# Modulated hybrid block: bidirectional gated delta scan, banded attention, gated output projection

A Trainium2 kernel in Tile, and a series of changes to it. Each change is traced through the code, then its result is given.

The kernel normalises and modulates 2 context chunks and 16 latent chunks of 128 tokens, and keeps the transposed result as the F32R high and low parts `hh` and `hl`. Dense products run on the tensor engine as three split matmuls into PSUM; the vector, scalar and GpSimd engines do convolutions, norms, rotary products and gates, and intermediates such as `Ksp`, `Vsp`, `Qsp` and `Dsp` go through DRAM tiles. Side work is written as Python generators: `qkv` advances its `beside` generator once per segment, so the instructions of `q_pass` are interleaved in code order with the linear branch. Slots come from tagged pools with a fixed number of buffers, a slot is free again after the last access to its tile, and the scheduler derives all semaphores from the recorded reads and writes.

## The inputs

The reference program's inputs, by name, type and shape:

~~~text
x: float32 [1, 2048, 1024]
c: float32 [1, 1024]
ctx: float32 [1, 256, 1024]
c_ctx: float32 [1024]
norm_w: float32 [1, 1024]
w_mod: float32 [1, 1024, 3072]
b_mod: float32 [1, 3072]
w_in: float32 [1, 1024, 5392]
conv_w: float32 [1, 5, 1536]
a_log: float32 [1, 2, 4]
dt_bias: float32 [1, 2, 4]
gdn_norm_w: float32 [1, 128]
q_norm_w: float32 [1, 64]
k_norm_w: float32 [1, 64]
sink: float32 [1, 8]
w_proj_a: float32 [1, 512, 1024]
w_proj_b: float32 [1, 512, 1024]
w_out: float32 [1, 1024, 1024]
~~~

## The kernel

This version passes the check below. Parts that the changes do not touch are left out, as marked.

~~~python
from contextlib import ExitStack, nullcontext
import numpy as np
import concourse.bass as bass
import concourse.tile as tile
from concourse import mybir
F32 = mybir.dt.float32
F32R = mybir.dt.float32r
BF16 = mybir.dt.bfloat16
AF = mybir.ActivationFunctionType
ALU = mybir.AluOpType
AX = mybir.AxisListType
PSUM = bass.MemoryType.PSUM
DRAM = bass.MemoryType.DRAM
L, LC, D = 2048, 256, 1024
KT = D // 128
NB, NCB = L // 128, LC // 128
NC = NB + NCB
H = 4
EPS = 1e-6
C_ST, C_QB = 1536, 2320
C_ZA, C_ZB, C_GA, C_GB = 1808, 2832, 3344, 4368
NST = 272
def f32(ap):
    return ap.bitcast(F32)
def hybrid(tc, ins, out, dbg=None, upto=9):
    nc = tc.nc
    V, S, G, T = nc.vector, nc.scalar, nc.gpsimd, nc.tensor
    ctx = ExitStack()
    with ctx:
        _hybrid(ctx, tc, nc, V, S, G, T, ins, out, dbg, upto)
def _hybrid(ctx, tc, nc, V, S, G, T, ins, out, dbg, upto):
    dma = nc.sync.dma_start
    adma = nc.scalar.dma_start
    dram = ctx.enter_context(tc.tile_pool(name="dram", bufs=1, space=DRAM))
    cst = ctx.enter_context(tc.tile_pool(name="cst", bufs=1))
    pers = ctx.enter_context(tc.tile_pool(name="pers", bufs=1))
    def dscr(name, shape, dt=F32):
        return dram.tile(shape, dt, name=name)
    def mem(tag):
        if dbg is not None:
            print("MEM", tag, tile.free_sbuf_bytes_per_partition(tc))
    def dump(name, t):
        if dbg is not None and name in dbg:
            dma(dbg[name], t)
    ident = cst.tile([128, 128], F32, name="ident")
    dma(ident, ins["k_mats"][0])
    identr = cst.tile([128, 128], F32R, name="identr")
    V.tensor_copy(identr, ident)
    w_in = ins["w_in"][0]
    expo = cst.tile([128, 2], F32, name="expo")
    V.memset(expo[:, 0:1], -0.5)
    V.memset(expo[:, 1:2], 0.5)
    def rsq(o, x, j=0):
        G.tensor_tensor(o, x, expo[:, j:j + 1].to_broadcast(list(x.shape)), op=ALU.pow)
    modA = pers.tile([128, KT, 2], F32, name="modA")
    modB = pers.tile([128, KT, 2], F32, name="modB")
    silc = pers.tile([128, KT, 2], F32, name="silc")
    bg = pers.tile([128, NC, 16], F32, name="bg")
    al = pers.tile([128, 8], F32, name="al")
    dtb = pers.tile([128, 8], F32, name="dtb")
    rstd = pers.tile([128, NC], F32, name="rstd")
    beta = pers.tile([128, NC, 8], F32, name="beta")
    g = pers.tile([128, NC, 8], F32, name="g")
    ghi = pers.tile([128, NC, 8], F32R, name="ghi")
    glo = pers.tile([128, NC, 8], F32R, name="glo")
    many = lambda nm, n, shape: [dscr(f"{nm}{i}", shape) for i in range(n)]
    Ksp = dscr("Ksp", [2, 2, 128, NC * 128])
    Vsp = dscr("Vsp", [NC, 128, 2, 128])
# ... lines 69 to 92 left out
    def hpool(name, groups):
        p = tc.tile_pool(name=name, bufs=1, side="right", reuse_waits="tile")
        hpools.append(p)
        p_ = p.__enter__()
        for gi in groups:
            n = LC if gi == 4 else 512
            hh[gi] = p_.tile([128, KT, n], F32R, name=f"hh{gi}", tag=f"hh{gi}")
            hl[gi] = p_.tile([128, KT, n], F32R, name=f"hl{gi}", tag=f"hl{gi}")
        return p_
# ... lines 102 to 105 left out
    def psum_phase(side, **banks):
        if pst[side]:
            pst[side][0].__exit__(None, None, None)
            pst[side] = None
        if banks:
            pst["n"] += 1
            pool = tc.tile_pool(name=f"ps{pst['n']}", bufs=1, space=PSUM, side=side, reuse_waits="tile")
            pst[side] = (pool, pool.__enter__(), banks)
            for tag, n in banks.items():
                pst[side][1].tile([128, 1024 if tag == "sc" else 512], F32, name=f"{tag}_", tag=tag, bufs=n)
    def psum(tag, shape, dt=F32, name=None):
        _, p, banks = pst["left" if tag in pst["left"][2] else "right"]
        return p.tile(shape, dt, name=name or tag, tag=tag, bufs=banks[tag])
    def acc(shape, dt=F32, name="acc"):
        return psum("acc", shape, dt, name)
    psum_phase("left", acc=3)
    psum_phase("right", hps=4, kt=1)
    def hsrc(c):
        if c < NCB:
            return hh[4][:, :, c * 128:c * 128 + 128], hl[4][:, :, c * 128:c * 128 + 128]
        b = c - NCB
        o = (b % 4) * 128
        return hh[b // 4][:, :, o:o + 128], hl[b // 4][:, :, o:o + 128]
    def scalars1():
# ... lines 130 to 135 left out
        buf = py.tile([128, 516], F32, name="spb", tag="y", bufs=4)
# ... lines 137 to 144 left out
        p = py.tile([128, 512], F32, name="spp", tag="cacc")[:, 0:144].rearrange("p (c n) -> p c n", n=8)
# ... lines 146 to 155 left out
    def decays(pool, matr, c, le, ge):
        dps = psum("gps", [128, H, 128], name="dps")
        n = 0
        for d, m in ((0, le), (1, ge)):
            for gx in (ghi, glo):
                gm = (pool.tile([128, H, 128], F32R, name="gm", bufs=2) if n < 2 else pb.tile([128, H, 128], F32R, name="gm", tag="dtl", bufs=1) if n == 2 else pb.tile([128, H, 128], F32R, name="gm", tag="st"))
# ... lines 162 to 169 left out
        dt = pb.tile([128, H, 128], F32, name="dt", tag="o")
        S.activation(dt, dps, AF.Exp)
        adma(Dsp[c], dt)
    def mod_gate(pool, ones):
        for n in range(2):
            cs_ = slice(2 * D + n * 512, 2 * D + n * 512 + 512)
            gacc = pool.tile([128, 512], F32, name="gacc", bufs=1)
            for k in range(KT):
                wm = pool.tile([128, 512], F32, name="wmg", bufs=2)
                dma(wm, ins["w_mod"][0, k * 128:(k + 1) * 128, cs_])
                S.activation(wm if k else gacc, wm, AF.Copy, scale=silc[:, k, 0:1])
                if k:
                    G.tensor_tensor(gacc, gacc, wm, op=ALU.add)
                yield
            yield
            gsum = psum(f"gd{n}", [1, 512], name=f"gsum{n}")
            T.matmul(gsum, lhsT=ones[:, 0:1], rhs=gacc, start=True, stop=True)
            grow = ev.tile([1, 512], F32, name="grow", tag="rt")
# ... lines 188 to 190 left out
            dma(gsp[:, n * 512:n * 512 + 512], grow)
            yield
    def weights(src, kt, by_act=False):
        wh = wq.tile([128, KT, 128], F32R, name="wh")
        wl = wq.tile([128, KT, 128], F32R, name="wl")
        for k in range(0, kt, 4):
            wr = wq.tile([128, 4, 128], F32, name="wr", bufs=2)
            dma(wr, src[k * 128:(k + 4) * 128].rearrange("(k p) c -> p k c", p=128))
            if by_act:
                S.copy(wh[:, k:k + 4], wr)
            else:
                G.tensor_scalar(wh[:, k:k + 4], wr, 1.0, 1.0, op0=ALU.mult, op1=ALU.mult)
            V.tensor_tensor(wl[:, k:k + 4], wr, f32(wh[:, k:k + 4]), op=ALU.subtract)
        return wh, wl
    ORDER = [8, 9, 10, 11, 4, 5, 6, 7]
    if True:
        px_ = tc.tile_pool(name="p0x", bufs=6, reuse_waits="tile")
        px = px_.__enter__()
        pm_ = tc.tile_pool(name="p0m", bufs=1, side="right", reuse_waits="tile")
        pm = pm_.__enter__()
        rows = pm.tile([40, 128], F32, name="rows")
        for r, n, src in ((0, 8, ins["c"]), (8, 8, ins["c_ctx"].rearrange("(o n) -> o n", o=1)),
                          (16, 8, ins["norm_w"]), (24, 16, ins["b_mod"][:, 0:2 * D])):
            dma(rows[r:r + n], src.rearrange("o (k p) -> (o k) p", p=128))
        cols = psum("kt", [128, 40], name="cols")
        T.transpose(cols, rows, ident[0:40, 0:40])
        craw = pm.tile([128, 40], F32, name="craw")
        V.tensor_copy(craw, cols)
        cc_ = craw[:, 0:16].rearrange("p (c k) -> p k c", c=2)
        nw, bm = craw[:, 16:24], craw[:, 24:40]
        ct = pm.tile([128, KT, 2], F32, name="ct")
        S.activation(ct, cc_, AF.Tanh, scale=0.5)
        V.scalar_tensor_tensor(ct, ct, 1.0, cc_, op0=ALU.add, op1=ALU.mult)
        V.tensor_scalar(silc, ct, 0.5, None, op0=ALU.mult)
        sil4 = pm.tile([128, KT, 4], F32R, name="sil4")
        V.tensor_copy(sil4[:, :, 0:2], silc)
        V.tensor_tensor(sil4[:, :, 2:4], silc, f32(sil4[:, :, 0:2]), op=ALU.subtract)
        sel = pm.tile([4, 2], F32, name="sel")
        V.tensor_tensor(sel, ident[0:4, 0:2], ident[0:4, 2:4], op=ALU.add)
        def load_x(c):
            xt = px.tile([128, D], F32, name="xt")
            src = ins["ctx"][0, c * 128:(c + 1) * 128] if c < NCB else ins["x"][0, (c - NCB) * 128:(c - NCB + 1) * 128]
            dma(xt, src)
            return xt
        def norm_x(c, xt):
            ss = px.tile([128, 2], F32, name="ss")
            for j in range(2):
                junk = px.tile([128, 512], BF16, name="junk", bufs=1)
# ... lines 239 to 241 left out
                else:
                    junk2 = px.tile([128, 512], BF16, name="junk2", bufs=1)
# ... lines 244 to 248 left out
        modT = pm.tile([128, 16, 2], F32, name="modT")
        for j in range(2):
            mps = [psum("acc" if n == 0 else "hps", [4, 512], name=f"mps{n}") for n in range(2)]
            for k in range(KT):
                wm = pm.tile([128, D], F32, name="wm", bufs=7)
                wm_dma = dma(wm, ins["w_mod"][0, k * 128:(k + 1) * 128, j * D:j * D + D])
                wmh = pm.tile([128, D], F32R, name="wmh", bufs=2)
                wml = pm.tile([128, D], F32R, name="wml", bufs=2)
# ... lines 257 to 266 left out
            mrow = pm.tile([4, D], F32, name="mrow", tag="wm", bufs=7)
# ... lines 268 to 278 left out
        def make_h(xts, hi, lo, cc):
            n = len(xts) * 128
            for k in range(0, KT, 2):
                h32 = px.tile([128, 2, 256], F32, name="h32", bufs=2)
                for i in range(2):
                    ps = psum("hps", [128, 512])
                    for j, xt in enumerate(xts):
                        T.transpose(ps[:, j * 128:(j + 1) * 128], xt[:, (k + i) * 128:(k + i + 1) * 128], ident)
                    S.activation(h32[:, i, :n], ps[:, :n], AF.Identity, scale=modA[:, k + i, cc:cc + 1],
                                 bias=modB[:, k + i, cc:cc + 1])
                G.tensor_scalar(hi[:, k:k + 2], h32[:, :, :n], 1.0, 1.0, op0=ALU.mult, op1=ALU.mult)
                V.tensor_tensor(lo[:, k:k + 2], h32[:, :, :n], f32(hi[:, k:k + 2]), op=ALU.subtract)
# ... lines 291 to 293 left out
        pa_ = tc.tile_pool(name="p1a", bufs=2, side="right", reuse_waits="tile")
        pa = pa_.__enter__()
        pw_ = tc.tile_pool(name="p1w", bufs=1, side="right", reuse_waits="tile")
        pw = pw_.__enter__()
        make_h(pre, hh[4], hl[4], 1)
        def tm_weights(col, n):
            wh = pw.tile([128, KT, NST], F32R, name="wh", tag="wh")
            wl = pw.tile([128, KT, NST], F32R, name="wl", tag="wl")
            for k in range(KT):
                wr = pw.tile([128, NST], F32, name="wr", tag="wr", bufs=3)
                dma(wr[:, :n], w_in[k * 128:(k + 1) * 128, col:col + n])
                S.copy(wh[:, k, :n], wr[:, :n])
                V.tensor_tensor(wl[:, k, :n], wr[:, :n], f32(wh[:, k, :n]), op=ALU.subtract)
            return wh[:, :, :n], wl[:, :, :n]
        def tm_dense(c, wh, wl, n):
            ps = acc([128, 512], name="tmps")
            xh, xl = hsrc(c)
            for k in range(KT):
                T.matmul(ps[:, :n], lhsT=xh[:, k], rhs=wh[:, k], start=k == 0, stop=False)
                T.matmul(ps[:, :n], lhsT=xl[:, k], rhs=wh[:, k], start=False, stop=False)
                T.matmul(ps[:, :n], lhsT=xh[:, k], rhs=wl[:, k], start=False, stop=k == KT - 1)
            return ps[:, :n]
        with tc.issue_after(wm_dma.ins):
            wh, wl = tm_weights(C_ST, NST)
        with tc.issue_after(wm_dma.ins):
            dma(al, ins["a_log"].rearrange("o d h -> o (d h)").to_broadcast([128, 8]))
            dma(dtb, ins["dt_bias"].rearrange("o d h -> o (d h)").to_broadcast([128, 8]))
        def norm_w(pool, nm):
            wn = pool.tile([128, 2, 64], F32, name="wn", bufs=1)
            with tc.issue_after(wm_dma.ins):
                dma(wn[:, 0], ins[nm].to_broadcast([128, 64]))
            x, y = (wn[:, j].rearrange("p (a h f) -> p a h f", a=2, h=2) for j in range(2))
            G.tensor_copy(y[:, :, 0], x[:, :, 1])
            G.tensor_copy(y[:, :, 1], x[:, :, 0])
            return wn
        def qk_norm_rope(pool, bufs, ps, nh, c, wn):
            ps = ps.rearrange("p (h d) -> p h d", d=64)
            sq = pool.tile([128, 4, 64], F32, name="sq", tag="sq", bufs=bufs)
            S.activation(sq[:, :nh], ps, AF.Square)
            ss = pool.tile([128, 4], F32, name="ssn", bufs=bufs)
            V.tensor_reduce(ss[:, :nh], sq[:, :nh], axis=AX.X, op=ALU.add)
            V.tensor_scalar(ss[:, :nh], ss[:, :nh], 1.0 / 64, EPS, op0=ALU.mult, op1=ALU.add)
            rsq(ss[:, :nh], ss[:, :nh])
            xn = pool.tile([128, 4, 64], F32, name="xn", bufs=bufs)[:, :nh]
            V.tensor_tensor(xn, ps, ss[:, :nh].unsqueeze(2).to_broadcast([128, nh, 64]), op=ALU.mult)
            y = xn
            if c < NCB:
                V.tensor_tensor(y, xn, wn[:, 0].unsqueeze(1).to_broadcast([128, nh, 64]), op=ALU.mult)
                return y
            cw = pool.tile([128, 2, 64], F32, name="cw", bufs=bufs)
            with tc.issue_after(wm_dma.ins):
                dma(cw, ins["k_rope"][(c - NCB) * 128:(c - NCB + 1) * 128])
            G.tensor_tensor(cw, cw, wn, op=ALU.mult)
            t2 = pool.tile([128, 4, 64], F32, name="t2", tag="sq", bufs=bufs)[:, :nh]
            halves = lambda t: t.rearrange("p h (a b f) -> p h a b f", a=2, b=2)
            sw = cw[:, 1].rearrange("p (a b f) -> p a b f", a=2, b=2)
            for b in range(2):
                V.tensor_tensor(halves(t2)[:, :, :, b], halves(xn)[:, :, :, 1 - b],
                                sw[:, :, b].unsqueeze(1).to_broadcast([128, nh, 2, 16]), op=ALU.mult)
            G.tensor_tensor(y, xn, cw[:, 0].unsqueeze(1).to_broadcast([128, nh, 64]), op=ALU.mult)
            V.tensor_tensor(y, y, t2, op=ALU.add)
            return y
        def state_pair(c, pss):
            raw = pa.tile([128, 2, 256], F32, name="raw")
            for i, ps in enumerate(pss):
                S.copy(bg[:, c + i], ps[:, 0:16])
                S.copy(raw[:, i], ps[:, 16:272])
            dma(Rsp[c:c + 2].rearrange("c p x -> p c x"), raw)
        def key_pair(pool, c, wk):
            raw = Rsp[c:c + 2].rearrange("c p (x h d) -> x p c h d", x=2, h=2)
            rk, rv = (pool.tile([128, 2, 2, 64], F32, name=nm, tag="xn") for nm in ("rk", "rv"))
            dma(rk, raw[0])
            dma(rv, raw[1])
            cws = []
            for i in range(2 if c >= NCB else 0):
                cw = pool.tile([128, 2, 64], F32, name="cw")
                dma(cw, ins["k_rope"][(c + i - NCB) * 128:(c + i - NCB + 1) * 128])
                hf = lambda t: t.rearrange("p (a h f) -> p a h f", a=2, h=2)
                G.tensor_tensor(cw[:, 0], cw[:, 0], wk, op=ALU.mult)
                for x in range(2):
                    G.tensor_tensor(hf(cw[:, 1])[:, :, x], hf(cw[:, 1])[:, :, x], hf(wk)[:, :, 1 - x], op=ALU.mult)
                cws.append(cw)
            vst = pb.tile([128, 2, 2, 2, 64], F32R, name="vst", tag="st")
            S.copy(vst[:, :, :, 0], rv)
            V.tensor_tensor(vst[:, :, :, 1], rv, f32(vst[:, :, :, 0]), op=ALU.subtract)
            dma(Vsp[c:c + 2].rearrange("c p h x -> p c (h x)"), f32(vst.rearrange("p c h x d -> p c (h x d)")))
            sq = pool.tile([128, 2, 2, 64], F32, name="ksq", tag="sq")
            S.activation(sq, rk, AF.Square)
            ss = pool.tile([128, 4], F32, name="kss", tag="ssn")
            V.tensor_reduce(ss, sq.rearrange("p c h d -> p (c h) d"), axis=AX.X, op=ALU.add)
            V.tensor_scalar(ss, ss, 1.0 / 64, EPS, op0=ALU.mult, op1=ALU.add)
            rsq(ss, ss)
            V.tensor_tensor(rk, rk, ss.rearrange("p (c h) -> p c h", c=2).unsqueeze(3).to_broadcast([128, 2, 2, 64]),
                            op=ALU.mult)
            if c < NCB:
                V.tensor_tensor(rk, rk, wk.unsqueeze(1).unsqueeze(1).to_broadcast([128, 2, 2, 64]), op=ALU.mult)
            else:
                t2 = pool.tile([128, 2, 2, 64], F32, name="kt2", tag="sq")
                for i, cw in enumerate(cws):
                    halves = lambda t: t[:, i].rearrange("p h (a b f) -> p h a b f", a=2, b=2)
                    sw = cw[:, 1].rearrange("p (a b f) -> p a b f", a=2, b=2)
                    for x in range(2):
                        V.tensor_tensor(halves(t2)[:, :, :, x], halves(rk)[:, :, :, 1 - x],
                                        sw[:, :, x].unsqueeze(1).to_broadcast([128, 2, 2, 16]), op=ALU.mult)
                for i, cw in enumerate(cws):
                    G.tensor_tensor(rk[:, i], rk[:, i], cw[:, 0].unsqueeze(1).to_broadcast([128, 2, 64]), op=ALU.mult)
                V.tensor_tensor(rk, rk, t2, op=ALU.add)
            for i in range(2):
                kh = pb.tile([128, 2, 2, 2, 64], F32R, name="kh", tag="st")
                S.copy(kh[:, :, 0], rk[:, i].unsqueeze(2).to_broadcast([128, 2, 2, 64]))
                V.tensor_tensor(kh[:, :, 1, 0], rk[:, i], f32(kh[:, :, 0, 0]), op=ALU.subtract)
                S.copy(kh[:, :, 1, 1], f32(kh[:, :, 1, 0]))
                kt = psum("zt", [128, 2, 2, 128], F32R, name="kt")
                for h in range(2):
                    for x in range(2):
                        T.transpose(kt[:, h, x], kh[:, h, x].rearrange("p r d -> p (r d)"), identr)
                ks = pb.tile([128, 2, 2, 128], F32, name="ks", tag="o")
                S.copy(ks, f32(kt))
                dma(Ksp[:, :, :, (c + i) * 128:(c + i + 1) * 128].rearrange("h x p t -> p h x t"), ks)
        def q_block(pool, c, hv, ps, wn):
            y = qk_norm_rope(pool, 2, ps, 4, c, wn)
            qh = pb.tile([128, 4, 2, 64], F32R, name="qh", tag="st")
            S.copy(qh[:, :, 0], y)
            V.tensor_tensor(qh[:, :, 1], y, f32(qh[:, :, 0]), op=ALU.subtract)
            kt = psum("zt", [128, 4, 128], F32R)
            for h in range(4):
                T.transpose(kt[:, h], qh[:, h].rearrange("p x d -> p (x d)"), identr)
            qs = pb.tile([128, 4, 128], F32, name="qs", tag="o")
            S.copy(qs, f32(kt))
            adma(Qsp[c - NCB, :, hv * 4:hv * 4 + 4], qs)
        mem("p1a")
        state_pair(0, [tm_dense(c, wh, wl, NST) for c in range(NCB)])
        for gi in range(8):
            xts = []
            for j in range(2):
# ... lines 429 to 434 left out
            if gi == 7:
                px_.__exit__(None, None, None)
                wq_ = tc.tile_pool(name="wts", bufs=2, reuse_waits="tile")
                wq = wq_.__enter__()
# ... lines 439 to 444 left out
    pers2_ = tc.tile_pool(name="pers2", bufs=1)
    pers2 = pers2_.__enter__()
    mats = pers2.tile([128, 5, 128], F32, name="mats")
    dma(mats, ins["k_mats"][1:6].rearrange("m p c -> p m c"))
    le, ge, gt, lt, ones = (mats[:, j] for j in range(5))
    br = pers2.tile([128, NC, 8], F32, name="br")
    brs = pers2.tile([128, NC, 8], F32, name="brs")
    npre = pers2.tile([128, NC, 8], F32, name="npre")
    suf = pers2.tile([128, NC, 8], F32, name="suf")
    tot = pers2.tile([128, NC, 8], F32, name="tot")
    ssk = pers2.tile([128, NC, H], F32, name="ssk")
    rk2 = pers2.tile([128, NC, H], F32, name="rk2")
    rin = pers2.tile([128, NC, H], F32, name="rin")
    alpha = pers2.tile([128, NB, H], F32, name="alpha")
    cw = pers2.tile([128, 12, 5], F32, name="cw")
    def fm_dense(ps, w, xh, xl, kt=KT):
        wh, wl = w
        for k in range(kt):
            T.matmul(ps, lhsT=wh[:, k], rhs=xh[:, k], start=k == 0, stop=False)
            T.matmul(ps, lhsT=wh[:, k], rhs=xl[:, k], start=False, stop=False)
            T.matmul(ps, lhsT=wl[:, k], rhs=xh[:, k], start=False, stop=k == kt - 1)
    def scalars2(pool):
# ... lines 467 to 476 left out
        for j in range(2):
            ps = psum("zt", [72, 128])
            T.transpose(ps, br[:, j * 9:j * 9 + 9].rearrange("p c d -> p (c d)"), ident)
            bt = pool.tile([72, 128], F32, name="bt", tag="st")
# ... lines 481 to 483 left out
    ev_ = tc.tile_pool(name="ev", bufs=2, reuse_waits="tile")
    ev = ev_.__enter__()
    py_ = tc.tile_pool(name="p1y", bufs=2, reuse_waits="tile")
    py = py_.__enter__()
    pb_ = tc.tile_pool(name="p1b", bufs=2, reuse_waits="tile")
# ... lines 489 to 492 left out
    def conv(y, m, n):
        a = py.tile([128, 512], F32, name="cacc")[:, :n]
        S.activation(a, y[:, 0:n], AF.Copy, scale=cw[:, m, 0:1])
        for t in range(1, 5):
            V.scalar_tensor_tensor(a, y[:, t:t + n], cw[:, m, t:t + 1], a, op0=ALU.mult, op1=ALU.add)
        S.activation(y[:, 0:n], a, AF.Tanh, scale=0.5)
        last_conv[0] = V.scalar_tensor_tensor(a, y[:, 0:n], 1.0, a, op0=ALU.add, op1=ALU.mult)
        return a
    def decay_of(h, c0, nn):
        dt = pb.tile([128, 4, 128], F32, name="dtl", bufs=1)[:, :nn]
        dma(dt, Dsp[c0:c0 + nn, :, h].rearrange("c p i -> p c i"))
        return dt
    def spill_blocks(d, t, c0, nn, h):
        for b in range(2):
            r = slice(b * 64, b * 64 + 64)
            dma(Nsp[d][c0:c0 + nn, h, b].rearrange("c r i -> r c i"), t[r, :, r])
        dma(offsp[d][c0:c0 + nn, :, h].rearrange("c r i -> r c i"), t[64:128, :, 0:64])
    def finish(m, z, c0, n):
# ... lines 511 to 515 left out
        if m < 4:
            dma(qTsp[h, :, b0 * 128:b0 * 128 + n], z)
            kT = pb.tile([128, 4, 128], F32, name="kTl", tag="st")
# ... lines 519 to 524 left out
        if m < 8:
            dt = decay_of(h, c0, nn)
            for j in range(nn):
                junk = pb.tile([128, 128], BF16, name="junk", bufs=1)
# ... lines 529 to 533 left out
            p = pb.tile([128, 4, 128], F32, name="p", tag="o")[:, :nn]
# ... lines 535 to 539 left out
        if m >= 4:
            st = pb.tile([128, 4, 128], F32, name="st")[:, :nn]
            S.copy(st, ps[:, :nn])
            spill((ksp if m < 8 else vsp)[c0:c0 + nn, :, h], st)
        if 4 <= m < 8:
# ... lines 545 to 547 left out
            pt = pb.tile([128, 4, 128], F32, name="pt", tag="o")[:, :nn]
            S.copy(pt, pps[:, :nn])
            spill_blocks(0, pt, c0, nn, h)
    def qkv(order, after, w=None, beside=()):
        w = w or weights(w_in[:, order[0] * 128:order[0] * 128 + 128], KT)
        beside = iter(beside)
        for mi, m in enumerate(order):
            segs = [(hh[4], hl[4], 0, LC)] if m >= 4 else []
            segs += [(hh[gi], hl[gi], NCB + gi * 4, 512) for gi in range(4)]
            ys = []
            for si, (xh, xl, c0, n) in enumerate(segs):
                ps = acc([128, 512], name="lps")[:, :n]
                fm_dense(ps, w, xh, xl)
                y = py.tile([128, 516], F32, name="y", bufs=4)
                S.copy(y[:, 2:2 + n], ps)
                if c0 <= NCB:
                    V.memset(y[:, 0:2], 0.0)
                else:
                    V.tensor_copy(y[:, 0:2], ys[-1][0][:, 512:514])
                    V.tensor_copy(ys[-1][0][:, 514:516], y[:, 2:4])
                if c0 == 0 or c0 == NCB + 12:
                    V.memset(y[:, n + 2:n + 4], 0.0)
                ys.append((y, c0, n))
                if si == 1:
                    nxt = order[mi + 1] if mi + 1 < len(order) else after
                    wnext = None if nxt is None else weights(w_in[:, nxt * 128:nxt * 128 + 128], KT)
                if si == len(segs) - 1:
                    w = wnext
                    done = [ys[-2], ys[-1]]
                elif c0 > NCB or c0 == 0:
                    done = [ys[-1 if c0 == 0 else -2]]
                else:
                    done = []
                for y_, c_, n_ in done:
                    finish(m, conv(y_, m, n_), c_, n_)
                next(beside, None)
            if 4 <= m < 8:
                sk = ssk[:, :, m % 4]
                G.tensor_scalar(sk, sk, 4 * EPS, 1.0, op0=ALU.add, op1=ALU.mult)
                V.reciprocal(rk2[:, :, m % 4], sk)
                rsq(rin[:, :, m % 4], sk, 1)
            if m < 4:
                aq = alpha[:, :, m]
                G.tensor_scalar(aq, aq, 4 * EPS, 1.0, op0=ALU.add, op1=ALU.mult)
                rsq(aq, aq)
                G.tensor_scalar(aq, aq, 0.5 * 128 ** -0.5, 1.0, op0=ALU.mult, op1=ALU.mult)
    mem("p1b")
    dc_ = tc.tile_pool(name="decay", bufs=1, side="right", reuse_waits="tile")
    dc = dc_.__enter__()
    def all_decays():
        matr = ev.tile([128, 4, 128], F32R, name="matr", tag="rt")[:, 0:2]
        V.tensor_copy(matr, mats[:, 2:4])
        scalars1()
        for c in range(NC):
            decays(dc, matr, c, le, ge)
            yield
    qkv(ORDER, None, first_w, all_decays())
    scalars2(pb)
    mem("p1b kv")
    dc_.__exit__(None, None, None)
    hpools.pop().__exit__(None, None, None)
    def q_pass(pool):
        wk = pool.tile([128, 64], F32, name="wk", bufs=1)
        dma(wk, ins["k_norm_w"].to_broadcast([128, 64]))
        wn = norm_w(pool, "q_norm_w")
        keys = iter(range(0, NC, 2))
        for hv in range(2):
            wh = pool.tile([128, KT, 256], F32R, name="qwh", bufs=1)
            wl = pool.tile([128, KT, 256], F32R, name="qwl", bufs=1)
            col = C_QB + hv * 256
            for k in range(0, KT, 2):
                wr = wq.tile([128, 2, 256], F32, name="wrq", tag="wr")
                dma(wr, w_in[k * 128:(k + 2) * 128, col:col + 256].rearrange("(k p) c -> p k c", p=128))
                G.tensor_scalar(wh[:, k:k + 2], wr, 1.0, 1.0, op0=ALU.mult, op1=ALU.mult)
                V.tensor_tensor(wl[:, k:k + 2], wr, f32(wh[:, k:k + 2]), op=ALU.subtract)
            for c in range(NCB, NC):
                q_block(pool, c, hv, tm_dense(c, wh, wl, 256), wn)
                if c % 2 == 1:
                    if c % 4 == 1:
                        key_pair(pool, next(keys), wk)
                    yield
        key_pair(pool, next(keys), wk)
    with tc.tile_pool(name="q_pass", bufs=2, side="right", reuse_waits="tile") as pq:
        jobs = q_pass(pq)
        qkv([0, 1, 2, 3], None, None, jobs)
        for _ in jobs:
            pass
    bs_ = tc.tile_pool(name="base", bufs=1, side="right", reuse_waits="tile")
    bs = bs_.__enter__()
    def runs(chunks):
        out = []
        for i, c in enumerate(chunks):
            if out and c == out[-1][1] + out[-1][2]:
                out[-1][2] += 1
            else:
                out.append([i, c, 1])
        return out
    def base(si, npool, pool, fr, bk):
        n = 8 * len(fr)
        h1 = max(32, n)
        N = npool.tile([128, 64, 64], F32, name="N")
        nb = npool.tile([128, 64], F32, name="nb")
# ... lines 650 to 657 left out
        for q in range(4):
# ... lines 659 to 661 left out
            V.tensor_tensor(N[h1:h1 + n, r, 0:w], N[h1:h1 + n, r, 0:w],
                            nb[h1:h1 + n, r].unsqueeze(2).to_broadcast([n, 16, w]), op=ALU.mult)
        yield 9
        A = N[0:h1 + n]
        for m in range(1, 63):
            tmp = pool.tile([128, 1376], F32, name="btmp")
# ... lines 668 to 671 left out
            V.tensor_tensor(A[:, m + 1:, 0:m], A[:, m + 1:, 0:m], tv, op=ALU.add)
            yield 2 * (65 + 1.04 * r * m) / 1e3
        for q in range(4):
            r, w = slice(q * 16, q * 16 + 16), 64 - q * 16
# ... lines 676 to 678 left out
        for d, chunks in ((0, fr), (1, bk)):
            p0 = d * h1
            dma(Xset[d][si].rearrange("c h b r j -> (c h b) (r j)"), N[p0:p0 + n].rearrange("p r j -> p (r j)"))
            for ci, c in enumerate(chunks):
                Xsp[d][c] = Xset[d][si][ci]
        yield 1
    def base4(fr, bk):
        N = bs2.tile([128, 64, 64], F32, name="N")
        nb = bs2.tile([128, 64], F32, name="nb")
        buf = bs2.tile([128, 1376], F32, name="btmp")
        X = buf[:, 0:1024].rearrange("p (r s) -> p r s", s=16)
# ... lines 690 to 697 left out
        for q in range(4):
            G.memset(X[q * 32:q * 32 + 32].rearrange("p r s -> p (r s)")[:, 16 * q:16 * q + 976:65], 1.0)
        yield
        for q in range(4):
            r, w = slice(q * 16, q * 16 + 16), q * 16 + 16
            V.tensor_tensor(N[0:32, r, 0:w], N[0:32, r, 0:w], nc_[:, 0:w].unsqueeze(1).to_broadcast([32, 16, w]), op=ALU.mult)
            V.tensor_tensor(N[0:32, r, 0:w], N[0:32, r, 0:w], nb[0:32, r].unsqueeze(2).to_broadcast([32, 16, w]), op=ALU.mult)
        for q in range(1, 4):
            dma(N[q * 32:q * 32 + 32], N[0:32])
        yield
        for m in range(63):
            r, n = 63 - m, m // 4 + 1
# ... lines 710 to 713 left out
            if m % 6 == 5:
                yield
        for d, chunks in ((0, fr), (1, bk)):
            for ci, c in enumerate(chunks):
                for q in range(4):
                    p0 = q * 32 + d * 16 + ci * 8
                    dma(X4sp[d, ci, q], X[p0:p0 + 8])
        yield
    def rest(ev, m, by_act):
        col, dst, mm = ((C_ZA, zasp, m) if m < 4 else (C_ZB, zbsp, m - 4) if m < 8 else
                        (C_GA, gasp, m - 8) if m < 16 else (C_GB, gbsp, m - 16))
        w = weights(w_in[:, col + mm * 128:col + mm * 128 + 128], KT, by_act)
        return w, dst, mm
    def rest_run(ev, job, m, gi):
        w, dst, mm = job
        ps = acc([128, 512], name="rps")
        fm_dense(ps, w, hh[gi], hl[gi])
        t = ev.tile([128, 512], F32, name="rt", bufs=2)
        S.activation(t, ps, AF.Tanh, scale=0.5)
        if m < 8:
            V.scalar_tensor_tensor(t, t, 1.0, ps, op0=ALU.add, op1=ALU.mult)
        (dma if m < 8 else adma)(dst[gi][mm], t)
    BESIDE = 15
    PACE = -1
    NWO = 5
    LAT = lambda *cs: [NCB + c for c in cs]
# ... lines 740 to 743 left out
    def gates(ms, gis, beside=(), by_act=False):
        beside = iter(beside)
        job = rest(ev, ms[0], by_act)
        for i, m in enumerate(ms):
            for j, gi in enumerate(gis):
                rest_run(ev, job, m, gi)
                if j == 0:
                    nxt = rest(ev, ms[i + 1], by_act) if i + 1 < len(ms) else None
                    next(beside, None)
            job = nxt
    bs2_ = tc.tile_pool(name="base2", bufs=1, reuse_waits="tile")
    bs2 = bs2_.__enter__()
    with tc.tile_pool(name="gate", bufs=1, reuse_waits="tile") as gp:
        gates(list(range(24)), (2, 3), mod_gate(gp, ones), by_act=True)
    LAST = (LAT(14, 15), LAT(0, 1))
# ... lines 759 to 763 left out
    last_base = base4(*LAST)
    next(last_base)
    mem("r1a")
    bs_.__exit__(None, None, None)
# ... lines 768 to 770 left out
    def paced(i):
        return tc.issue_after(units_done[i]) if 0 <= i < len(units_done) else nullcontext()
    def att_consts(pool):
        kc = pool.tile([128, 2, 2, LC], F32R, name="kc")
        for h in range(2):
            dma(f32(kc[:, h]), Ksp[h, :, :, 0:LC].rearrange("x p t -> p x t"))
        vc = pool.tile([128, NCB, 2, 128], F32R, name="vc")
        dma(f32(vc), Vsp[0:NCB].rearrange("c p h x -> p c h x"))
        band = pool.tile([128, 9, 128], F32, name="band", bufs=1)
# ... lines 780 to 783 left out
        sk = pool.tile([128, 2, 8], F32, name="sk")
# ... lines 785 to 787 left out
    def attention(pool, big, blocks, cc):
        kc, vc, sk, band = cc
        def queries(n):
            lo_b, hi_b = max(n - 1, 0), min(n + 1, NB - 1)
            nw_ = hi_b - lo_b + 1
            W = nw_ * 128
            t0 = (NCB + lo_b) * 128
            qT = pool.tile([128, 8, 128], F32R, name="qT")
            dma(f32(qT), Qsp[n])
            kw = big.tile([128, 2, 2, 384], F32R, name="kw")
            for h in range(2):
                dma(f32(kw[:, h, :, :W]), Ksp[h, :, :, t0:t0 + W].rearrange("x p t -> p x t"))
            vw = pool.tile([128, 3, 2, 128], F32R, name="vw", bufs=2)
            dma(f32(vw[:, :nw_]), Vsp[NCB + lo_b:NCB + hi_b + 1].rearrange("c p h x -> p c h x"))
            return kw, vw, qT, nw_
        def scores(n, kv, qq):
            kw, vw, qT, nw_ = qq
            W = nw_ * 128
            p = big.tile([128, 4, 640], F32, name="pr", bufs=3)
            sm = pool.tile([128, 4, 4], F32, name="sm", bufs=3)
# ... lines 808 to 821 left out
            es = pool.tile([128, 4], F32, name="es")
# ... lines 823 to 830 left out
        def weighted(n, kv, qq, p):
            kw, vw, qT, nw_ = qq
            szb = pool.tile([64, 4, 128], F32, name="szb", bufs=1)
# ... lines 834 to 838 left out
            for kb in range(nk):
# ... lines 840 to 842 left out
                ph = big.tile([128, 4, 128], F32R, name="ph")
                S.copy(ph, pt)
                pl = pool.tile([128, 4, 128], F32R, name="pl")
# ... lines 846 to 850 left out
            t = pool.tile([64, 4, 128], F32, name="avt", bufs=1)
# ... lines 852 to 857 left out
        def start(i):
            n, kv = units[i]
            if n not in qs:
                qs[n] = queries(n)
            pr[i] = scores(n, kv, qs[n])
        AHEAD = 2
# ... lines 864 to 869 left out
    def in_step(products):
        first = None
        for h in range(H):
            for p in products:
                with tc.issue_after(first.ins) if first else nullcontext():
                    i = p(h)
                first = i
    def merge(pool, cs):
        hs = range(H)
        Xs, offs, tp = [], [], []
        for d, c in enumerate(cs):
            X = pool.tile([128, H, 128], F32, name=f"mx{d}", bufs=2)
            G.memset(X, 0.0)
            if c in LAST[d]:
                x4 = pool.tile([128, 4, H, 16], F32, name="x4")
# ... lines 885 to 893 left out
            off = pool.tile([128, H, 64], F32, name=f"moff{d}", bufs=2)
# ... lines 895 to 906 left out
        y0, y1 = offs[0], pool.tile([128, H, 64], F32, name="my1")
        W, X = pool.tile([128, H, 128], F32, name="mw", bufs=2), Xs[1]
# ... lines 909 to 925 left out
    def scan_consts(pool):
        gw = pool.tile([128, 1], F32, name="gw")
        dma(gw, ins["gdn_norm_w"][0].rearrange("(p o) -> p o", o=1))
        V.tensor_scalar(gw, gw, 0.5, None, op0=ALU.mult)
        al2 = pool.tile([128, NB, H], F32, name="al2")
        V.tensor_tensor(al2, alpha, alpha, op=ALU.mult)
        V.tensor_scalar(al2, al2, 1.0 / 128, None, op0=ALU.mult)
        return gw, al2
    def finalize(pool, b, o, cs, d):
        gw, al2 = cs
        ss = pool.tile([128, H], F32, name="fss", bufs=2)
        for h in range(H):
            junk = pool.tile([128, 128], BF16, name="fjunk")
# ... lines 939 to 944 left out
        sza = pool.tile([128, H, 128], F32, name="sza", bufs=2)
        dma(sza, zasp[b // 4][:, :, b % 4 * 128:b % 4 * 128 + 128].rearrange("h p t -> p h t"))
        def rest():
            ps = psum(f"mg{1 - d}", [128, H, 128], name="fps")
            for h in range(H):
                T.transpose(ps[:, h], o[:, h], ident)
            V.scalar_tensor_tensor(sza, ps, gw, sza, op0=ALU.mult, op1=ALU.mult)
            dma(yasp[b // 4][:, :, b % 4 * 128:b % 4 * 128 + 128].rearrange("h p t -> p h t"), sza)
        return rest
    def scan(pool, pool2, cs, after):
# ... lines 955 to 959 left out
        def bc(t, d, c):
            return t[:, c, d * 4:d * 4 + 4].unsqueeze(2).to_broadcast([128, H, 128])
        def chain(d, st, W):
            c = orders[d][st]
            last = st == NC - 1
            k4 = pool.tile([128, H, 128], F32, name=f"k4{d}", bufs=2)
            if not last:
                dma(k4, ksp[c])
            x = pool.tile([128, H, 128], F32, name=f"x{d}", bufs=2)
# ... lines 969 to 971 left out
            if S0 is not None:
                kT4 = pool.tile([128, H, 128], F32, name=f"kT{d}")
# ... lines 974 to 983 left out
            if not last:
                v3 = pool.tile([128, H, 128], F32, name=f"v3{d}")
                V.tensor_tensor(v3, vps, bc(brs, d, c), op=ALU.mult)
            v2 = None
            if c >= NCB:
                v2 = pool.tile([128, H, 128], F32, name=f"v2{d}", bufs=2)
                for h in range(H):
                    S.activation(v2[:, h], vps[:, h], AF.Copy, scale=br[:, c, d * 4 + h:d * 4 + h + 1])
            if not last:
# ... lines 993 to 995 left out
                S1 = pool.tile([128, H, 128], F32, name=f"S{d}", bufs=2)
# ... lines 997 to 1005 left out
        def output(d, st, S0, v2):
            c = orders[d][st]
            b = c - NCB
            qT4 = pool2.tile([128, H, 128], F32, name=f"qT{d}", bufs=2)
            dma(qT4, qTsp[:, :, b * 128:(b + 1) * 128].rearrange("h p t -> p h t"))
            qd = pool2.tile([128, H, 128], F32, name=f"qd{d}", bufs=2)
# ... lines 1012 to 1018 left out
            oa = pool2.tile([128, H, 128], F32, name=f"oa{d}", bufs=2)
# ... lines 1020 to 1035 left out
        W = merge(pool, [orders[d][0] for d in range(2)])
        for st in range(NC):
# ... lines 1038 to 1040 left out
            if st + 1 < NC:
                W = merge(pool, [orders[d][st + 1] for d in range(2)])
# ... lines 1043 to 1047 left out
            if 2 <= st < NC - 2:
                with tc.high_priority(-after), tc.issue_after(last_S[0].ins):
                    next(last_base, None)
        for b, oa, d in late:
            finalize(pool2, b, oa, cs, d)()
    with tc.tile_pool(name="scan", bufs=1, side="right", reuse_waits="tile") as scp:
        scl_ = tc.tile_pool(name="scan2", bufs=1, reuse_waits="tile")
# ... lines 1055 to 1064 left out
    def proj_w():
        wp.extend([hA.tile([128, 4, D], F32R, name=f"wp{x}", tag=f"h{x}{a}") for x in "hl"] for a in range(2))
        for j in range(2):
            cs_ = slice(j * 512, j * 512 + 512)
            for a, nm in enumerate(("w_proj_a", "w_proj_b")):
                wh, wl = wp[a]
                for k in range(4):
                    wr = wq.tile([128, 512], F32, name="wpr", tag="wr", bufs=2)
                    dma(wr, ins[nm][0, k * 128:k * 128 + 128, cs_])
                    S.copy(wh[:, k, cs_], wr)
                    G.tensor_tensor(wl[:, k, cs_], wr, f32(wh[:, k, cs_]), op=ALU.subtract)
            yield
    def load_y(pool, gi):
        yy = []
        for src, po, tags in ((yasp, wq, ("wh", "wl")), (ybsp, pool, ("ybh", "ybl"))):
            hs, ls = [], []
            for k in range(4):
                if k % 2 == 0:
                    yh = po.tile([128, 2, 512], F32R, name="yh", tag=tags[0])
                    yl = po.tile([128, 2, 512], F32R, name="yl", tag=tags[1])
                yr = wq.tile([128, 512], F32, name="yr", tag="wr", bufs=2)
# ... lines 1086 to 1092 left out
    def project(pool, wp, gi, yy=None, first=-99):
        yy = yy or load_y(pool, gi)
        for m in range(KT):
# ... lines 1096 to 1098 left out
            for j, tsp in enumerate((gasp, gbsp)):
# ... lines 1100 to 1106 left out
                if j == 0:
                    t = ev.tile([128, 512], F32, name="ta", tag="rt", bufs=2)
                else:
                    t = pool.tile([128, 512], F32, name="tb")
# ... lines 1111 to 1119 left out
    al_ = tc.tile_pool(name="attl", bufs=2, reuse_waits="tile")
    al = al_.__enter__()
    ar_ = tc.tile_pool(name="attr", bufs=2, side="right", reuse_waits="tile")
# ... lines 1123 to 1127 left out
    with tc.tile_pool(name="proj", bufs=2, reuse_waits="tile") as pj:
        next(halves)
        yy = load_y(pj, 1)
        next(halves)
        for j, gi in enumerate((1, 2, 0)):
            project(pj, wp, gi, yy, 8 * j + 8 + PACE)
# ... lines 1134 to 1142 left out
    with tc.tile_pool(name="p4r", bufs=2, side="right", reuse_waits="tile") as pr4, \
            tc.tile_pool(name="p4", bufs=2, reuse_waits="tile") as p4:
        halves = [2 * gi + j for gi in (1, 2, 0, 3) for j in range(2)]
        def load_half(i):
            pool = pr4 if i % 2 == 0 else p4
            yh = pool.tile([128, KT, 256], F32R, name=f"yh{i % 2}", bufs=1)
            yl = pool.tile([128, KT, 256], F32R, name=f"yl{i % 2}", bufs=1)
            for k in range(0, KT, 2):
                yr = pr4.tile([128, 2, 256], F32, name="yq")
                adma(yr, ysp[halves[i] // 2][:, k:k + 2, halves[i] % 2 * 256:halves[i] % 2 * 256 + 256])
                S.copy(yh[:, k:k + 2], yr)
                V.tensor_tensor(yl[:, k:k + 2], yr, f32(yh[:, k:k + 2]), op=ALU.subtract)
            return yh, yl
        woh, wol = [], []
        with tc.high_priority(tc.cur_priority - p_last):
            yy = load_half(0)
            for k in range(KT):
                if k < NWO:
                    pool = pr4 if k < 2 else p4
                    woh.append(pool.tile([128, D], F32R, name=f"woh{k}", bufs=1))
                    wol.append(pool.tile([128, D], F32R, name=f"wol{k}", bufs=1))
                else:
                    if (k - NWO) % 2 == 0:
                        wo4 = hA.tile([128, 4, D], F32R, name="wo4", tag=("hh0", "hl0")[(k - NWO) // 2])
                    woh.append(wo4[:, (k - NWO) % 2 * 2])
                    wol.append(wo4[:, (k - NWO) % 2 * 2 + 1])
                for n in range(2):
                    ns = slice(n * 512, n * 512 + 512)
                    wr = pr4.tile([128, 512], F32, name="wor", bufs=4)
# ... lines 1172 to 1174 left out
        gbc = p4.tile([128, D], F32, name="gbc", bufs=1)
        dma(gbc, gsp.to_broadcast([128, D]))
        for i, hb in enumerate(halves):
            yh, yl = load_half(i) if i else yy
            tiles = [(tb, n, acc([128, 512], name="ops")) for tb in range(2) for n in range(2)]
            def products(tb, n, ps, ks):
                sl = slice(tb * 128, tb * 128 + 128)
                ns = slice(n * 512, n * 512 + 512)
                for k in ks:
                    T.matmul(ps, lhsT=yh[:, k, sl], rhs=woh[k][:, ns], start=k == 0, stop=False)
                    T.matmul(ps, lhsT=yh[:, k, sl], rhs=wol[k][:, ns], start=False, stop=False)
                    T.matmul(ps, lhsT=yl[:, k, sl], rhs=woh[k][:, ns], start=False, stop=k == KT - 1)
# ... lines 1187 to 1189 left out
            for tb, n, ps in tiles:
# ... lines 1191 to 1193 left out
                if n == 0:
                    xr = p4.tile([128, D], F32, name="xr")
                    dma(xr, ins["x"][0, b * 128:(b + 1) * 128])
                t = p4.tile([128, 512], F32, name="og")
# ... lines 1198 to 1209 left out
def constants():
# ... lines 1211 to 1216 left out
    cols = np.tile(np.arange(64, dtype=np.float32), L // 64)
# ... lines 1218 to 1224 left out
_INS = ["x", "c", "ctx", "c_ctx", "norm_w", "w_mod", "b_mod", "w_in", "conv_w", "a_log", "dt_bias",
        "gdn_norm_w", "q_norm_w", "k_norm_w", "sink", "w_proj_a", "w_proj_b", "w_out"]
def kernel(**inputs):
# ... lines 1228 to 1233 left out
    for n, a in host.items():
        arrays[f"in_{n}_dram"] = a
        aps[n] = nc.dram_tensor(f"in_{n}_dram", a.shape, mybir.dt.from_np(a.dtype), kind="ExternalInput").ap()
    o = nc.dram_tensor("out_0_dram", (1, L, D), F32, kind="ExternalOutput").ap()
# ... lines 1238 to 1242 left out
~~~

## The check

Each version is built for the chip and then run in the instruction-level simulator with its race detector on. The run must end, and the outputs must be finite and agree with the reference within bounds. A version can fail by a data race (a PSUM bank conflict among them), a semaphore race, a deadlock, NaN or inf, wrong values, a read of memory that it has not written, or a refusal by the build. The simulator fills memory that was never written with NaN and refuses most reads of bytes that still belong to an earlier tile. Tile gives a tile its slot at its first write; tiles of one tag take their slots in the order in which the code first writes them, while other ready work may be reordered; a deadlock over slots is found when the kernel is built.

## Change 1, to the kernel above

~~~diff
--- before.py
+++ after.py
@@ -410,6 +410,7 @@
                 ks = pb.tile([128, 2, 2, 128], F32, name="ks", tag="o")
                 S.copy(ks, f32(kt))
                 dma(Ksp[:, :, :, (c + i) * 128:(c + i + 1) * 128].rearrange("h x p t -> p h x t"), ks)
+            yield
         def q_block(pool, c, hv, ps, wn):
             y = qk_norm_rope(pool, 2, ps, 4, c, wn)
             qh = pb.tile([128, 4, 2, 64], F32R, name="qh", tag="st")
~~~

A `yield` is added at the end of `key_pair`, after its loop over the two chunks, and its callers in `q_pass` stay as printed. Two things are to be checked: whether each call of `key_pair` in `q_pass` issues the instructions of its body, and whether `Ksp` and `Vsp` are written for all `NC` chunks before `att_consts` and `queries` read them.

`key_pair(pool, next(keys), wk)` stands twice in `q_pass`, both times as a bare statement. With a `yield` in its body, `key_pair` is a generator function: the call evaluates `next(keys)`, binds the arguments and returns an object whose body starts only when something iterates over it. Neither statement iterates over it or keeps it. The calls at c = 5, 9, 13 and 17 of both `hv` trips and the one behind the loops use up all nine values of `range(0, NC, 2)` and issue no instruction.

The printed stores to `Ksp` and `Vsp` are in that body alone, so 0 of the 18 chunks are stored. A DRAM tile without a writer also gives its readers nothing to wait for. In `queries` an interior block has `nw_` = 3 and `W` = 384, so `Ksp[h, :, :, t0:t0 + W]` fetches 2 × 128 × 384 elements per head, and every one is memory never written, which the simulator holds as NaN. The `Vsp` load, further down in the same function, meets the same lack of data. The attention keys are NaN.

Verdict: it produces NaN or inf.

Result: the version produced NaN or inf.

~~~text
NonfiniteError: Ksp_81 has 98304 nan elements, 100%
~~~

## Change 2, to the kernel above

~~~diff
--- before.py
+++ after.py
@@ -385,6 +385,7 @@
             rsq(ss, ss)
             V.tensor_tensor(rk, rk, ss.rearrange("p (c h) -> p c h", c=2).unsqueeze(3).to_broadcast([128, 2, 2, 64]),
                             op=ALU.mult)
+            yield
             if c < NCB:
                 V.tensor_tensor(rk, rk, wk.unsqueeze(1).unsqueeze(1).to_broadcast([128, 2, 2, 64]), op=ALU.mult)
             else:
@@ -410,6 +411,7 @@
                 ks = pb.tile([128, 2, 2, 128], F32, name="ks", tag="o")
                 S.copy(ks, f32(kt))
                 dma(Ksp[:, :, :, (c + i) * 128:(c + i + 1) * 128].rearrange("h x p t -> p h x t"), ks)
+            yield
         def q_block(pool, c, hv, ps, wn):
             y = qk_norm_rope(pool, 2, ps, 4, c, wn)
             qh = pb.tile([128, 4, 2, 64], F32R, name="qh", tag="st")
@@ -610,7 +612,7 @@
         wk = pool.tile([128, 64], F32, name="wk", bufs=1)
         dma(wk, ins["k_norm_w"].to_broadcast([128, 64]))
         wn = norm_w(pool, "q_norm_w")
-        keys = iter(range(0, NC, 2))
+        keys = (step for c in range(0, NC, 2) for step in key_pair(pool, c, wk))
         for hv in range(2):
             wh = pool.tile([128, KT, 256], F32R, name="qwh", bufs=1)
             wl = pool.tile([128, KT, 256], F32R, name="qwl", bufs=1)
@@ -623,10 +625,10 @@
             for c in range(NCB, NC):
                 q_block(pool, c, hv, tm_dense(c, wh, wl, 256), wn)
                 if c % 2 == 1:
-                    if c % 4 == 1:
-                        key_pair(pool, next(keys), wk)
+                    next(keys, None)
                     yield
-        key_pair(pool, next(keys), wk)
+        for _ in keys:
+            yield
     with tc.tile_pool(name="q_pass", bufs=2, side="right", reuse_waits="tile") as pq:
         jobs = q_pass(pq)
         qkv([0, 1, 2, 3], None, None, jobs)
~~~

`key_pair` becomes a generator with a `yield` mid-body and one at its end, and `q_pass` advances a flattened `keys` by one step per two query blocks, draining the rest afterwards. Two things are to be checked: whether the steps of `keys` all run before the `pq` pool closes, and whether `rk` and `cws`, held across the middle `yield`, leave `q_block` the `xn`, `cw` and `sq` slots it needs.

`keys` gives two steps per pair, 9 × 2 = 18. The two `hv` trips take 8 each, `for _ in keys:` takes the last two, and `for _ in jobs:` runs `q_pass` to its end inside the `with` block. All steps run before `pq` closes.

`pq` has two slots each for `cw` and `sq`. Pair 0 makes no `cws`, since `range(2 if c >= NCB else 0)` is empty for it. Step 3, behind query block 7, begins pair 2 and fills and scales two `cw` tiles, whose last reads stand behind the middle `yield`. `rk` keeps one `xn` slot, which leaves one for block 8.

Block 8 now needs a `cw` for its `k_rope` rows, with 0 of 2 slots free. Its `t2`, tag `sq`, is first written by a multiply that reads this `cw`, so it waits. Pair 2's `kt2` is a later tile of tag `sq`, so its first write comes behind that of `t2`. Pair 2's `cw` slots are freed only by the multiplies into `kt2` and those after them. `cw` waits for `kt2`, `kt2` for `t2`, `t2` for `cw`: a deadlock over slots.

Verdict: it deadlocks.

Result: the version deadlocked.

~~~text
DeadlockException: Deadlock detected!
Tile cw_5167 (needed by I-5168, InstDMACopy from kernel.py::345) is waiting for a slot of tag 'cw' (without tag= or offset=, a tile's tag is its name) of pool 'q_pass' (bufs=2); all of that tag's slots are held by cw_5015, cw_5020.
Tile wrq_6106 (needed by I-6107, InstDMACopy from kernel.py::622) is waiting for a slot of tag 'wr' of pool 'wts' (bufs=2); all of that tag's slots are held by wrq_6098, wrq_6102.
Tile qwh_6096 (needed by I-6100, InstTensorScalarPtr from kernel.py::623) is waiting for a slot of tag 'qwh' (without tag= or offset=, a tile's tag is its name) of pool 'q_pass' (bufs=1); all of that tag's slots are held by qwh_4505.
[cut]
~~~

## Change 3, to the kernel above

~~~diff
--- before.py
+++ after.py
@@ -410,6 +410,7 @@
                 ks = pb.tile([128, 2, 2, 128], F32, name="ks", tag="o")
                 S.copy(ks, f32(kt))
                 dma(Ksp[:, :, :, (c + i) * 128:(c + i + 1) * 128].rearrange("h x p t -> p h x t"), ks)
+            yield
         def q_block(pool, c, hv, ps, wn):
             y = qk_norm_rope(pool, 2, ps, 4, c, wn)
             qh = pb.tile([128, 4, 2, 64], F32R, name="qh", tag="st")
@@ -610,7 +611,7 @@
         wk = pool.tile([128, 64], F32, name="wk", bufs=1)
         dma(wk, ins["k_norm_w"].to_broadcast([128, 64]))
         wn = norm_w(pool, "q_norm_w")
-        keys = iter(range(0, NC, 2))
+        keys = (step for c in range(0, NC, 2) for step in key_pair(pool, c, wk))
         for hv in range(2):
             wh = pool.tile([128, KT, 256], F32R, name="qwh", bufs=1)
             wl = pool.tile([128, KT, 256], F32R, name="qwl", bufs=1)
@@ -623,10 +624,10 @@
             for c in range(NCB, NC):
                 q_block(pool, c, hv, tm_dense(c, wh, wl, 256), wn)
                 if c % 2 == 1:
-                    if c % 4 == 1:
-                        key_pair(pool, next(keys), wk)
+                    next(keys, None)
                     yield
-        key_pair(pool, next(keys), wk)
+        for _ in keys:
+            yield
     with tc.tile_pool(name="q_pass", bufs=2, side="right", reuse_waits="tile") as pq:
         jobs = q_pass(pq)
         qkv([0, 1, 2, 3], None, None, jobs)
~~~

`key_pair` becomes a generator with one `yield` at its end, and `q_pass` advances a flattened `keys` once per two query blocks, draining what is left afterwards. Two things are to be checked: whether all nine pairs reach `Ksp` and `Vsp` before attention reads them, and whether the tags `xn`, `cw`, `sq`, `st` and `o`, shared with `q_block`, can grant slots in the new order.

`keys` now yields once per pair, 9 steps, each behind a whole body of `key_pair` with its stores to `Vsp` and `Ksp`. `next(keys, None)` runs at every odd `c` from 3 to 17: eight pairs in the first `hv` trip and the ninth at c = 3 of the second. The seven calls left return `None`, and `for _ in keys:` finds nothing. `for _ in jobs:` ends `q_pass` above the definitions of `att_consts` and `attention`, so all 18 chunks are stored earlier in the code than any load, and the tracked accesses order the loads behind the stores.

A body with `c >= NCB` takes two tiles each of `xn` (`rk`, `rv`), `cw`, `sq` (`ksq`, `kt2`) and `o`, and three of `st` (`vst` and two `kh`), with two slots per tag. `vst` is last read by the `Vsp` store, `ksq` by the reduction, each `kh` by its transposes, `cws` by the products, `rk` by the subtractions into `kh`. All these reads stand in front of the `yield`, so no slot of a pair is freed by code that follows in `q_block` or `finish`. `q_block` likewise finishes with its tiles before `next(keys, None)`. Each wait points only to earlier code.

Verdict: it passes the check.

Result: the version passed the check.

## Change 4, to the kernel above

~~~diff
--- before.py
+++ after.py
@@ -385,6 +385,7 @@
             rsq(ss, ss)
             V.tensor_tensor(rk, rk, ss.rearrange("p (c h) -> p c h", c=2).unsqueeze(3).to_broadcast([128, 2, 2, 64]),
                             op=ALU.mult)
+            yield
             if c < NCB:
                 V.tensor_tensor(rk, rk, wk.unsqueeze(1).unsqueeze(1).to_broadcast([128, 2, 2, 64]), op=ALU.mult)
             else:
@@ -410,6 +411,7 @@
                 ks = pb.tile([128, 2, 2, 128], F32, name="ks", tag="o")
                 S.copy(ks, f32(kt))
                 dma(Ksp[:, :, :, (c + i) * 128:(c + i + 1) * 128].rearrange("h x p t -> p h x t"), ks)
+            yield
         def q_block(pool, c, hv, ps, wn):
             y = qk_norm_rope(pool, 2, ps, 4, c, wn)
             qh = pb.tile([128, 4, 2, 64], F32R, name="qh", tag="st")
@@ -610,7 +612,7 @@
         wk = pool.tile([128, 64], F32, name="wk", bufs=1)
         dma(wk, ins["k_norm_w"].to_broadcast([128, 64]))
         wn = norm_w(pool, "q_norm_w")
-        keys = iter(range(0, NC, 2))
+        keys = (step for c in range(0, NC, 2) for step in key_pair(pool, c, wk))
         for hv in range(2):
             wh = pool.tile([128, KT, 256], F32R, name="qwh", bufs=1)
             wl = pool.tile([128, KT, 256], F32R, name="qwl", bufs=1)
~~~

`key_pair` gains a `yield` mid-body and one at its end, and `keys` becomes a generator over its steps, while the lines in `q_pass` that use `keys` stay as printed. Two things are to be checked: whether `rk` and `cws`, kept across the middle `yield`, leave `q_block` the slots it needs, and whether the calls of `next(keys)` and `key_pair` store every pair to `Ksp` and `Vsp`.

Inside the `hv` loop `next(keys)` still runs only under `if c % 4 == 1:`, at c = 5, 9, 13 and 17 of each trip, and each call advances half a pair. Pair 0 takes the steps at 5 and 9 and makes no `cws`. The step at 13 starts pair 2: it fills two `cw` tiles, the tag's two slots, and stops while `rk` and `cws` are still to be read. `rk` leaves one `xn` slot for block 14.

Query block 14 comes before the step at 17. Its `cw` finds 0 of 2 slots free. Its `t2`, tag `sq`, is first written from that `cw`. Pair 2's `kt2`, tag `sq` too, stands later in the code and must be first written behind `t2`. The reads that free pair 2's `cw` tiles begin with the multiplies into `kt2`. So `cw` waits for `kt2`, `kt2` for `t2`, and `t2` for `cw`.

The calls hold a second fault: `key_pair(pool, next(keys), wk)` gets `None` and drops an unstarted generator, and 9 of 18 steps store only 8 of 18 chunks to `Ksp`. That would show as NaN in simulation, but the slot deadlock already stops the build.

Verdict: it deadlocks.

Result: the version deadlocked.

~~~text
DeadlockException: Deadlock detected!
Tile cw_5646 (needed by I-5647, InstDMACopy from kernel.py::345) is waiting for a slot of tag 'cw' (without tag= or offset=, a tile's tag is its name) of pool 'q_pass' (bufs=2); all of that tag's slots are held by cw_5529, cw_5534.
Tile dtl_5797 (needed by I-5798, InstDMACopy from kernel.py::505) is waiting for a slot of tag 'dtl' (without tag= or offset=, a tile's tag is its name) of pool 'p1b' (bufs=1); all of that tag's slots are held by dtl_5763.
Tile lps_5954 (needed by I-5955, InstMatmult from kernel.py::465) is waiting for a slot of tag 'acc' of pool 'ps1' (bufs=3); all of that tag's slots are held by tmps_5665, tmps_5815, tmps_5867.
[cut]
~~~
